# A change to a kernel

A Trainium2 kernel in raw Bass. Each change is traced through the code before it is run; then its result is given, and at the end why.

## The inputs

From the reference program:

~~~python
D_MODEL = 1024
BATCH = 1
SEQ = 1024
DEPTH = 1
GRID_W = 64
CTX_LEN = 256
EPS = 1e-6
ROPE_THETA = 10000.0
Q_BLOCK = 128
BRANCH_WIDTH = D_MODEL // 2
N_BRANCH = 3
DA_HEADS = 4
DA_V_DIM = BRANCH_WIDTH // DA_HEADS
DA_QK_DIM = DA_V_DIM // 2
POOL_WINDOWS = (2, 4, 8, 16)
POOL_GROUPS = 4
POOL_GROUP = BRANCH_WIDTH // POOL_GROUPS
WA_HEAD_DIM = 64
WA_HEADS = BRANCH_WIDTH // WA_HEAD_DIM
WA_KV_HEADS = 2
WA_GROUP = WA_HEADS // WA_KV_HEADS
WA_WINDOW = 128
WA_BLOCK = 128
D_FF = ((8 * D_MODEL + 3 * 256 - 1) // (3 * 256)) * 256
IN_SPLITS = (
    DA_HEADS * 2 * DA_QK_DIM,
    DA_HEADS * 2 * DA_QK_DIM,
    DA_HEADS * DA_V_DIM,
    BRANCH_WIDTH,
    WA_HEADS * WA_HEAD_DIM,
    WA_KV_HEADS * WA_HEAD_DIM,
    WA_KV_HEADS * WA_HEAD_DIM,
    N_BRANCH * D_MODEL,
)
kernel_name = 'hybrid_diffattn_pool_swa_adaln_block'
_drawn_inputs = setup_inputs
def setup_inputs(seed: int = 0) -> dict:
    key = jax.random.key(seed)
    ks = jax.random.split(key, 17)
    def nrm(k, shape, s):
        return jax.random.normal(k, shape, jnp.float32) * s
    return {
        'x': nrm(ks[0], (BATCH, SEQ, D_MODEL), 1.0),
        'c': nrm(ks[1], (BATCH, D_MODEL), 1.0),
        'ctx': nrm(ks[2], (BATCH, CTX_LEN, D_MODEL), 1.0),
        'c_ctx': nrm(ks[3], (D_MODEL,), 1.0),
        'w_ada': nrm(ks[4], (DEPTH, D_MODEL, 6 * D_MODEL), 0.5 * D_MODEL ** -0.5),
        'b_ada': nrm(ks[5], (DEPTH, 6 * D_MODEL), 0.02),
        'norm_g': 1.0 + nrm(ks[6], (DEPTH, 4, D_MODEL), 0.02),
        'w_in': nrm(ks[7], (DEPTH, D_MODEL, IN_WIDTH), D_MODEL ** -0.5),
        'da_lambda': nrm(ks[8], (DEPTH, 4, DA_QK_DIM), 0.1),
        'da_subln_g': 1.0 + nrm(ks[9], (DEPTH, DA_V_DIM), 0.02),
        'pool_w': nrm(ks[10], (DEPTH, POOL_GROUPS, POOL_GROUP, POOL_GROUP), POOL_GROUP ** -0.5),
        'pool_scale': 1.0 + nrm(ks[11], (DEPTH, BRANCH_WIDTH), 0.02),
        'wa_sink': nrm(ks[12], (DEPTH, WA_HEADS), 0.5),
        'w_branch': nrm(ks[13], (DEPTH, N_BRANCH, BRANCH_WIDTH, D_MODEL), BRANCH_WIDTH ** -0.5),
        'w_out': nrm(ks[14], (DEPTH, D_MODEL, D_MODEL), D_MODEL ** -0.5),
        'w_ffn_in': nrm(ks[15], (DEPTH, D_MODEL, 2 * D_FF), D_MODEL ** -0.5),
        'w_ffn_out': nrm(ks[16], (DEPTH, D_FF, D_MODEL), D_FF ** -0.5),
    }
def setup_inputs(seed=0):
    import zlib
    import numpy as np
    out = dict(_drawn_inputs(seed))
    spreads = {}
    factors = {'norm_g': 4.145, 'da_lambda': 5.024, 'da_subln_g': 8.0, 'pool_scale': 8.0, 'wa_sink': 8.0}
    for name, (base, spread) in spreads.items():
        noise = np.random.default_rng([zlib.crc32(name.encode()), seed]).standard_normal(out[name].shape)
        drawn = base * np.exp(spread * noise) if base else spread * noise
        out[name] = jnp.asarray(drawn.astype(out[name].dtype))
    for name, factor in factors.items():
        out[name] = (out[name] * factor).astype(out[name].dtype)
    return out
~~~

## The kernel

This version passes the check below. Parts that the changes do not touch are left out, as marked.

~~~python
import math
from contextlib import ExitStack
import numpy as np
import concourse.bass as bass
from concourse import mybir
F32 = mybir.dt.float32
F32R = mybir.dt.float32r
BF16 = mybir.dt.bfloat16
ALU = mybir.AluOpType
ACT = mybir.ActivationFunctionType
AX = mybir.AxisListType
P = 128
D = 1024
SEQ = 1024
# ... lines 15 to 17 left out
TL = SEQ // P
TT = TOK // P
HALF = 512
NH = SEQ // HALF
GRID_W = 64
EPS = 1e-6
ROPE_THETA = 10000.0
HD = 64
DA_HEADS = 4
DA_V = 128
WA_HEADS = 8
WA_KV = 2
WA_GROUP = WA_HEADS // WA_KV
BW = 512
BC = BW // P
# ... lines 33 to 41 left out
def parts_product(pe, out, stat, mov, first, last, onto=False):
# ... lines 43 to 47 left out
    def __init__(self, eng, sem, base=0):
        self.eng, self.sem, self.base, self.n = eng, sem, base, 0
# ... lines 50 to 54 left out
    def link(self, ins):
        self.did(ins)
        self.settle()
# ... lines 58 to 63 left out
        mm = pe.matmul(out, sl, mh, start=False, stop=last)
# ... lines 65 to 70 left out
def mixer_in(nc, sem, block, banks, io, keep):
    h_hi, h_lo, ident, neg_lam, sub_g = (keep[n] for n in ("h_hi", "h_lo", "ident", "neg_lam", "sub_g"))
# ... lines 73 to 75 left out
    PRODUCTS = 7
    UN = [(c, k) for c in range(3) for k in range(KC)]
# ... lines 78 to 81 left out
    before = lambda kinds, p: sum(PAIRS[i] in kinds for i in range(p))
    assert [len(order[k]) for k in "gru"] == [12, 6, 2]
    with ExitStack() as ctx:
        sb = lambda n, s, d=F32: ctx.enter_context(nc.sbuf_tensor(n, s, d))
# ... lines 86 to 94 left out
        turn = sb("turn", [P, 4, KH, HALF], F32R)
# ... lines 96 to 100 left out
        ring = sb("ring", [P, PRODUCTS, 2, KH, P], F32R)
# ... lines 102 to 127 left out
        LATE = [14, 15, 16, 17]
# ... lines 129 to 136 left out
        rows = spare[0:2, 512:1024].rearrange("p (a n) -> p a n", a=2)
# ... lines 138 to 146 left out
        turned, full_ready, hi_ready, dve = sem("in_turned"), sem("in_full"), sem("in_hi"), sem("in_dve")
# ... lines 148 to 172 left out
        def tiles_of(p):
            if p == 1:
                return [(0, 0)]
            if p and PAIRS[p - 1] == "r":
                n = before("r", p - 1)
                return [(1 + 2 * n, 0), (2 + 2 * n, 1)]
            return []
# ... lines 180 to 401 left out
        def _(act):
# ... lines 403 to 574 left out
            def late_products(p):
# ... lines 576 to 578 left out
                for j in (2, 3):
                    act.wait_ge(late_in[j], 32 + 17 * n + 16)
                    for k in range(KC):
                        ins = act.activation(late_w[j][:, k, :], late_w[j][:, k, :], ACT.Copy, scale=keep["silu_x"][:, k:k + 1])
# ... lines 583 to 627 left out
        def _(pool):
# ... lines 629 to 674 left out
        def _(v):
# ... lines 676 to 691 left out
            def normalise(c):
                a, b = CH[c][0], CH[c][-1] + 1
                v.wait_ge(rs_ready, c + 1)
                ch.link(v.reciprocal(rs[:, a:b], rs[:, a:b]))
                for t in CH[c]:
                    v.tensor_scalar(xt[c][:, t - a, :], xt[c][:, t - a, :], rs[:, t:t + 1], None, ALU.mult).then_inc(xn_ready, 1)
# ... lines 698 to 719 left out
            for i in range(2):
                ins = v.tensor_tensor_reduce(out=lamp[:, i, :], in0=lamv[:, 2 * i, :], in1=lamv[:, 2 * i + 1, :],
# ... lines 722 to 854 left out
            def late_sums(p, j, between=lambda: None):
# ... lines 856 to 870 left out
                for k in range(KC):
                    if k == 2:
                        between()
                    for a, out in enumerate(outs):
                        if k == 0:
                            v.wait_ge(late_in[j + a], 32 + 16 * (n // 4 + 1))
                            ins = v.tensor_scalar(out, late_w[j + a][:, 0, :], silu_x[:, 0:1], None, ALU.mult)
                        else:
                            v.wait_ge(dve, ch.n - (a == 0 or k < KC - 1))
                            ins = v.scalar_tensor_tensor(out=out, in0=late_w[j + a][:, k, :], scalar=silu_x[:, k:k + 1], in1=out,
# ... lines 881 to 922 left out
def load_head_qk(io, sp, h, buffers, landed):
    q, k, ks, _ = buffers
    split = lambda tile, part: io["qk"][tile, part].rearrange("(s d) n -> d s n", d=HD)
    for part, a in ((0, 0), (1, HD)):
# ... lines 927 to 934 left out
def window_buffers(keep):
    q, k, ks, val = keep["head0"]
# ... lines 937 to 940 left out
    for dst, a, part in ((k_st, 0, 0), (k_st, HD, 1), (k_sw, 0, 1), (k_sw, HD, 0)):
# ... lines 942 to 944 left out
        for part, a in ((0, 0), (1, HD)):
            src = io["qk"][8 + 2 * kv + n, part].rearrange("(s d) n -> d s n", d=HD)
            sp.dma_start(qs[n][a:a + HD, :, 0:SEQ].bitcast(F32), src[:, :, 0:SEQ]).then_inc(landed, 16)
def diff(nc, sem, block, banks, io, keep):
    psum, ident, neg_lam, o, ss = keep["psum"], keep["ident"], keep["neg_lam"], keep["o"], keep["o_ss"]
    TILES = DA_HEADS * TL
    LAG_TURN, LAG_AV = 2, 3
    COLS = [(0, HALF), (HALF, HALF), (2 * HALF, TOK - 2 * HALF)]
    with ExitStack() as ctx:
        sb = lambda n, s, d=F32: ctx.enter_context(nc.sbuf_tensor(n, s, d))
# ... lines 955 to 959 left out
        q_st, k_st, k_sw, val = zip(*heads)
        e = [[sb(f"e{b}{s}", [P, TOK]) for s in range(2)] for b in range(2)]
        a = [sb(f"a{b}", [P, TOK]) for b in range(2)]
        at = [sb(f"at{b}", [P, TT, P]) for b in range(2)]
        junk = sb("junk_d", [P, P])
        mx = sb("mx", [P, 2])
        neg_m = sb("neg_m", [P, 2, 2])
        sums = sb("sums", [P, 2, 2])
        rec = sb("rec", [P, 4, 2])
# ... lines 969 to 980 left out
        sc_done, neg_ready, exp_done = ([sem(f"da_{n}{s}") for s in range(2)] for n in ("sc", "neg", "exp"))
        a_ready, av_done, o_ready, sq_done, dve = sem("da_a"), sem("da_av"), sem("da_o"), sem("da_sq"), sem("da_dve")
        turned, free = ([sem(f"da_{n}{b}") for b in range(2)] for n in ("turned", "free"))
# ... lines 984 to 987 left out
        RING = ("low", "high", "last")
        KEYS = {"low": range(0, 4), "high": range(4, 8), "last": range(8, TT)}
        STEPS = TILES + LAG_AV
        def slot(i, what):
            t = i - LAG_TURN
            n = 3 * t + (RING.index(what) if t < TILES else 0)
            return n % 2, n // 2
        @block.sync
        def _(sp):
# ... lines 997 to 1045 left out
        def _(pool):
# ... lines 1047 to 1080 left out
        def _(pe):
            def use(i, what):
                b, used = slot(i, what)
                pe.wait_ge(free[b], used + 1)
                return b, banks[6 + b]
# ... lines 1086 to 1102 left out
            def turn(t, i, what):
                b, bank = use(i, what)
# ... lines 1105 to 1108 left out
            def products(t, bank):
                for k in range(TT):
                    mm = pe.matmul(bank[:, 2 * P:3 * P], at[t % 2][:, k, :], val[t // TL % 2][:, k, :], start=(k == 0), stop=(k == TT - 1))
                return mm
            def step(i):
# ... lines 1114 to 1121 left out
                if 0 <= t < TILES:
                    turn(t, i, "high")
                    bank = turn(t, i, "last")
                elif t >= TILES:
                    _, bank = use(i, "last")
                if t >= 1:
                    for what in RING:
                        b, used = slot(i - 1, what)
# ... lines 1130 to 1135 left out
        def _(act):
# ... lines 1137 to 1143 left out
            def copy_out(i, what):
                b, used = slot(i, what)
                act.wait_ge(turned[b], used + 1)
                tiles, t = KEYS[what], i - LAG_TURN
                act.activation(at[t % 2][:, tiles[0]:tiles[-1] + 1, :],
                               banks[6 + b].rearrange("p (k n) -> p k n", n=P), ACT.Copy).then_inc(free[b], 1)
            def copy_last(i):
                b, used = slot(i, "last")
# ... lines 1152 to 1177 left out
            def step(i):
# ... lines 1179 to 1189 left out
                if i == TL:
                    act.wait_ge(const_in, 48)
                    act.activation(const["mask_r"][:], mask, ACT.Copy).then_inc(const_ready, 1)
                    act.activation(const["ident_r"][:], ident[:], ACT.Copy).then_inc(const_ready, 1)
# ... lines 1194 to 1198 left out
        def _(v):
            def maximum(ch, i, s):
                v.wait_ge(sc_done[s], i + 1)
                ch.link(v.tensor_reduce(mx[:, s:s + 1], psum[:, 3 * s * HALF:3 * s * HALF + TOK], AX.X, ALU.max))
                v.tensor_scalar(neg_m[:, i % 2, s:s + 1], mx[:, s:s + 1], -SCALE, None, ALU.mult).then_inc(neg_ready[s], 1)
            def reciprocals(ch, i):
                for s in range(2):
                    v.wait_ge(exp_done[s], i + 2)
                ch.link(v.reciprocal(rec[:, i % 4, :], sums[:, i % 2, :]))
                ch.link(v.tensor_scalar(c1[:, i % 2:i % 2 + 1], rec[:, i % 4, 1:2], sums[:, i % 2, 0:1], neg_lam[:, 0:1],
                                        ALU.mult, ALU.mult))
            def combine(t):
                if t >= 2:
                    b, used = slot(t - 2 + LAG_TURN, "last")
                    v.wait_ge(turned[b], used + 1)
                v.scalar_tensor_tensor(out=a[t % 2][:], in0=e[t % 2][1][:], scalar=c1[:, t % 2:t % 2 + 1],
                                       in1=e[t % 2][0][:], op0=ALU.mult, op1=ALU.add).then_inc(a_ready, 1)
            v.wait_ge(last["c12"], last["pairs"])
            v.wait_ge(last["c21"], last["pairs"])
            for b in range(2):
                v.sem_inc(free[b], 1)
            v.sem_inc(a_ready, 2)
            ch = Chain(v, dve)
            for i in range(STEPS):
# ... lines 1223 to 1227 left out
                if i < TILES:
                    reciprocals(ch, i)
                if i == TILES:
                    v.wait_ge(const_in, 48)
                    v.tensor_scalar(const["nsink"][:], const["sink"][:], -1.0, None, ALU.mult).then_inc(const_ready, 1)
def load_window_keys(io, sp, kv, dst, w, first, landed):
    k = io["qk"][12]
    for tile, a, part in ((dst[0], 0, 0), (dst[0], HD, 1), (dst[1], 0, 1), (dst[1], HD, 0)):
        sp.dma_start(tile[a:a + HD].bitcast(F32), k[part, kv * HD:(kv + 1) * HD, first:first + w]).then_inc(landed, 16)
def window(nc, sem, block, banks, io, keep):
    psum, ident, y_hi, y_lo = keep["psum"], keep["ident"], keep["y_hi"], keep["y_lo"]
    o_da, ss, sub_g = keep["o"], keep["o_ss"], keep["sub_g"]
    KU = 2 * TL
    UN = WA_KV * KU
    BAND = 3 * P
    KEYS = CTX + BAND
    GROUPS = 2 * BC
    DA_STEPS = [9 + 3 * g for g in range(GROUPS)]
    POOL_STEPS = [7 + 3 * g for g in range(GROUPS)]
    ROW_STEPS = (4, 4, 5, 5)
    with ExitStack() as ctx:
        sb = lambda n, s, d=F32: ctx.enter_context(nc.sbuf_tensor(n, s, d))
# ... lines 1250 to 1256 stand in the diff
        e = [[sb(f"we{b}{s}", [P, KEYS]) for s in range(2)] for b in range(2)]
        pt = [sb("wpt0", [P, 2, KEYS // P, P]), pt1]
        kc1 = keep["wa_kc1"]
        ident_r, mask_r, sink, nsink, pscale = (keep["wa_const"][n] for n in ("ident_r", "mask_r", "sink", "nsink", "pscale"))
        (pw_hi, pw_lo), pw = keep["pw"], keep["wa_pw"]
        row_in_sb = [keep["rows"][:, n, :] for n in range(4)]
# ... lines 1263 to 1271 left out
        first = keep["merge_first"]
        qk_in, v_in, v1_in, rows_in, pw_in = keep["qk_in"], sem("wa_v_in"), sem("wa_v1_in"), sem("wa_rows_in"), sem("wa_pw_in")
        q1_in, kc1_in, k1_in = sem("wa_q1_in"), sem("wa_kc1_in"), [sem(f"wa_k1_in{n}") for n in range(2)]
        ones_ready, sums_read = sem("wa_ones"), sem("wa_sums_read")
        pool_step = sem("wa_pool")
        pw_ready, pooled_ready, late_ready, late_out = sem("wa_pw"), sem("wa_pooled"), sem("wa_late"), sem("wa_late_out")
# ... lines 1278 to 1284 stand in the diff
            return kv, rest // 2, rest % 2
        def tiles_of(u):
            blk = at(u)[1]
            return [0, 1] + [2 + b for b in range(max(blk - 1, 0), min(blk + 2, TL))]
# ... lines 1289 to 1305 stand in the diff
                if i == COND_STEPS[n]:
                    ring["cond", n, 0] = len(ring)
            for n in range(4):
                if i == ROW_STEPS[n]:
                    ring["row", n, 0] = len(ring)
            if i in DA_STEPS:
                ring["da", DA_STEPS.index(i), 0] = len(ring)
        def slot(what, u, part=0):
            n = ring[what, u, part]
            return n % 4, n // 4
        def last_use(b):
            return free[b], max(n // 4 for n in ring.values() if n % 4 == b) + 2
# ... lines 1318 to 1324 stand in the diff
        def _(sp):
            def load_v(kv, landed):
                v = io["vals"][DA_HEADS].rearrange("t p (g d) -> g p t d", g=WA_KV)[kv]
                sp.dma_start(val[kv][:, 2:TT, :], v[:, 0:TL, :]).then_inc(landed, 16)
                sp.dma_start(val[kv][:, 0:2, :], v[:, TL:TT, :]).then_inc(landed, 16)
            sp.wait_ge(*att["cleared"])
            sp.sem_inc(passed, 1)
            load_v(0, v_in)
            for done in ("products", "last_out", "squares"):
                sp.wait_ge(*att[done])
            for i in range(2):
                sp.dma_start(row_in_sb[2 * i], io["b_ada"][0:1, (2 + 3 * i) * D:(3 + 3 * i) * D].to_broadcast([P, D])).then_inc(rows_in, 16)
                sp.dma_start(row_in_sb[2 * i + 1], io["norm_g"][1 + 2 * i:2 + 2 * i, :].to_broadcast([P, D])).then_inc(rows_in, 16)
            sp.wait_ge(*att["late"])
            for n in range(2):
                for part, a in ((0, 0), (1, HD)):
                    src = io["qk"][10 + n, part].rearrange("(s d) n -> d s n", d=HD)
                    for s, y in enumerate((y_hi, y_lo)):
                        sp.dma_start(y[2][a:a + HD, 2 + n, :].bitcast(F32), src[:, s, 0:SEQ]).then_inc(q1_in, 16)
# ... lines 1344 to 1358 left out
        def _(pe):
            def use(what, u, part=0):
                b, used = slot(what, u, part)
                pe.wait_ge(free[b], used + 1)
                return b, banks[4 + b]
            def scores(u):
                kv, blk, pair = at(u)
                if u == 0:
                    pe.wait_ge(qk_in, 16 * (8 + WA_GROUP))
# ... lines 1368 to 1374 left out
                band = tiles_of(u)[2]
                width = (len(tiles_of(u)) - 2) * P
                for s in range(2):
                    if u == 0:
                        for done in att["exps"][s]:
                            pe.wait_ge(*done)
                    else:
                        pe.wait_ge(exp_done[s], u + 1)
                    here = slice(blk * P, (blk + 1) * P)
                    q = (y_hi, y_lo)[s][2][:, 2 + pair, here] if kv else q_st[pair][:, s, here]
                    keys = (kc1[:, 0, :], kc1[:, 1, :]) if kv else (k_st[:, 0:CTX], k_sw[:, 0:CTX])
# ... lines 1386 to 1391 left out
                    if width == BAND:
                        mm = pe.matmul(out.rearrange("p (a n) -> p a n", n=P)[:, sides, :], ident_r[:],
                                       mask_r[:].rearrange("p (a n) -> p a n", n=P)[:, sides, :], start=False, stop=True)
                    else:
                        m0 = (band - 2 - (blk - 1)) * P
# ... lines 1397 to 1406 stand in the diff
            def products(u):
                kv = at(u)[0]
                if u % KU == 0:
                    pe.wait_ge((v_in, v1_in)[kv], 16 * 2)
# ... lines 1411 to 1427 stand in the diff
                for n in range(4):
                    mm = pe.transpose(bank[:, n * P:(n + 1) * P], on[g % 2][:, n, :], ident[:])
                mm.then_inc(turned[b], 1)
            def pool_product(g):
                b, bank = use("pool", g)
# ... lines 1433 to 1435 left out
                parts_product(pe, bank, weight, (y_part(y_hi, 1, g), y_part(y_lo, 1, g)), True, True).then_inc(turned[b], 1)
            def row_sum(n):
# ... lines 1438 to 1440 left out
                b, bank = use("row", n)
                pe.matmul(bank, ones, late_rows[:, n * HALF:(n + 1) * HALF], start=True, stop=True).then_inc(turned[b], 1)
            def cond_sums(part):
                b, bank = use("cond", part)
# ... lines 1445 to 1447 left out
                for n in range(KC):
                    mm = pe.matmul(bank[:, n:n + 1], keep["stage"][part][:, n * P:(n + 1) * P], one[:], start=True, stop=True)
                mm.then_inc(turned[b], 1)
            pe.wait_ge(*att["cleared"])
            pe.sem_inc(passed, 1)
# ... lines 1453 to 1455 left out
            drain["pe"](drain["steps"][1])
            scores(1)
            drain["pe"](drain["steps"][2])
            cond_sums(1)
            for i in range(1, STEPS):
# ... lines 1461 to 1479 stand in the diff
                    if i == ROW_STEPS[n]:
# ... lines 1481 to 1490 stand in the diff
                keys = len(tiles_of(u)) * P
                act.wait_ge(neg_ready[s], u + 1)
                act.wait_ge(sc_done[s], u + 1)
                if u >= 2:
                    b, used = slot("turn", u - 2, len(squares(u - 2)) - 1)
                    act.wait_ge(turned[b], used + 1)
                act.activation(e[u % 2][s][:, 0:keys], psum[:, 2 * s * HALF + CTX:2 * s * HALF + CTX + keys], ACT.Exp, scale=SCALE,
                               bias=neg_m[:, u % 2, s:s + 1], accum_out=sums[:, u % 2, s:s + 1]).then_inc(exp_done[s], 1)
# ... lines 1499 to 1514 stand in the diff
                out = (gate_row, late_row)[n // NH]
                if n == 0:
                    act.wait_ge(cond_done, 2)
                act.activation(out[:, n % NH * HALF:(n % NH + 1) * HALF], banks[4 + b], ACT.Copy).then_inc(sums_read, 1)
                act.wait_ge(sums_read, n + 1)
                act.sem_inc(free[b], 1)
            def da_hi(g):
                b, used = slot("da", g)
                act.wait_ge(turned[b], used + 1)
                act.wait_ge(late_out, 16)
                act.activation(y_part(y_hi, 0, g), banks[4 + b], ACT.Copy, scale=sub_g[:, 0:1]).then_inc(ya_hi_ready, 1)
            def pool_hi(g):
                b, used = slot("pool", g)
                act.wait_ge(turned[b], used + 1)
                act.activation(y_part(y_hi, 1, g), banks[4 + b], ACT.Copy, scale=pscale[:, g // NH:g // NH + 1]).then_inc(pooled_ready, 1)
            act.wait_ge(*att["cleared"])
            act.sem_inc(passed, 1)
            for done in att["exps"]:
                act.wait_ge(*done[0])
            for s in range(2):
                act.sem_inc(exp_done[s], 1)
            for b in range(2):
                act.sem_inc(free[b], 1)
            for i in range(STEPS):
                if i < 2:
                    drain["act"](drain["steps"][i])
                if i < UN:
                    exp(i, 0)
                    exp(i, 1)
                if i == 1:
                    act.sem_inc(free[3], 1)
# ... lines 1546 to 1561 stand in the diff
                for n in range(4):
                    if i == ROW_STEPS[n]:
                        row_copy(n)
                if i in DA_STEPS:
# ... lines 1566 to 1571 stand in the diff
            pool.memset(ones, 1.0).then_inc(ones_ready, 1)
            pool.wait_ge(rows_in, 64)
            ch = Chain(pool, pool_step)
            for i, out in enumerate((gate_row[:], late_row)):
                pool.wait_ge(sums_read, 2 * i + 2)
                ch.link(pool.tensor_tensor(out, out, row_in_sb[2 * i], ALU.add))
                ch.link(pool.tensor_tensor(out, out, row_in_sb[2 * i + 1], ALU.mult))
            pool.sem_inc(late_ready, 1)
            pool.wait_ge(pw_in, 16)
            pool.tensor_copy(pw_hi[:], pw[:]).then_inc(pw_ready, 1)
# ... lines 1582 to 1594 stand in the diff
                kv, blk, pair = at(u)
                keys, head = len(tiles_of(u)) * P, kv * WA_GROUP + 2 * pair + s
                v.wait_ge(sc_done[s], u + 1)
# ... lines 1598 to 1638 stand in the diff
                v.scalar_tensor_tensor(out=y_part(y_lo, 0, g), in0=banks[4 + b], scalar=sub_g[:, 0:1],
                                       in1=y_part(y_hi, 0, g).bitcast(F32), op0=ALU.mult, op1=ALU.subtract).then_inc(free[b], 1)
            def pool_lo(g):
                b, used = slot("pool", g)
                v.wait_ge(pooled_ready, g + 1)
                v.scalar_tensor_tensor(out=y_part(y_lo, 1, g), in0=banks[4 + b], scalar=pscale[:, g // NH:g // NH + 1],
                                       in1=y_part(y_hi, 1, g).bitcast(F32), op0=ALU.mult, op1=ALU.subtract).then_inc(free[b], 1)
            ch = Chain(v, dve)
            v.wait_ge(*att["cleared"])
            v.sem_inc(passed, 1)
            v.memset(one[:], 1.0).then_inc(one_ready, 1)
            v.wait_ge(const_ready, 3)
            for i in range(STEPS):
                if i - 1 in COND_STEPS:
                    n = COND_STEPS.index(i - 1)
                    b, used = slot("cond", n)
                    v.wait_ge(small_in, 32)
                    v.wait_ge(turned[b], used + 1)
                    ins = v.tensor_tensor(m2[:, n * KC:(n + 1) * KC], banks[4 + b][:, 0:KC], bias_t[:, (3 + n) * KC:(4 + n) * KC], ALU.add)
                    ins.then_inc(free[b], 1)
                    v.wait_ge(free[b], used + 2)
                if i - 1 == COND_STEPS[-1]:
                    v.tensor_copy(B2[:], m2[:, 0:KC]).then_inc(cond_done, 1)
                    v.scalar_tensor_tensor(out=A2[:], in0=m2[:, KC:2 * KC], scalar=1.0, in1=norm_t[:, 2, :], op0=ALU.add,
                                           op1=ALU.mult).then_inc(cond_done, 1)
# ... lines 1664 to 1670 stand in the diff
                if i - 1 in DA_STEPS:
# ... lines 1672 to 1697 stand in the diff
    first = {"hi": sem("mg_w0_hi"), "lo": sem("mg_w0_lo"), "acc": sem("mg_acc")}
    def product(pe, i, ks=range(BC)):
        pe.wait_ge(first["lo"], i + 1)
        for k in ks:
            mm = wide_product(pe, [banks[2 * i + n] for n in range(NH)], (w0_hi[:, i, k, :], w0_lo[:, i, k, :]),
                              [(y_hi[i][:, k, n * HALF:(n + 1) * HALF], y_lo[i][:, k, n * HALF:(n + 1) * HALF])
                               for n in range(NH)], k == 0, k == BC - 1)
        if k == BC - 1:
            mm.then_inc(first["acc"], 1)
    def hi(act, i):
        if i == 0:
            act.wait_ge(keep["b_in"][0], 16)
        act.activation(w0_hi[:, i], keep["b_raw"][0][:, i], ACT.Copy).then_inc(first["hi"], 1)
# ... lines 1711 to 1713 left out
    first["product"], first["act"], first["pool"] = product, hi, lo
    keep["merge_first"] = first
def merge(nc, sem, block, banks, io, keep):
    y_hi, y_lo, m = keep["y_hi"], keep["y_lo"], keep["m"]
    psum, first, done = keep["psum"], keep["merge_first"], keep["branches"]
    with ExitStack() as ctx:
        sb = lambda n, s, d=F32: ctx.enter_context(nc.sbuf_tensor(n, s, d))
        w_raw, w_in = keep["b_raw"], keep["b_in"]
        w_hi, w_lo = zip(*[[sb(f"b_{n}{j}", [P, 3, BC, P], F32R) for n in ("hi", "lo")] for j in range(2)])
# ... lines 1723 to 1729 left out
        keep["merge"] = {"rows": (m_ready, KC), "early_rows": (m_ready, KC - 1), "products": (acc_done, 3 * KC),
# ... lines 1731 to 1733 left out
        def _(sp):
            for j in range(2):
                sp.dma_start(keep["stage"][j][:], io["w_out"][j * P:(j + 1) * P, :]).then_inc(keep["o_in"][j], 16)
            sp.wait_ge(*done["rows"])
# ... lines 1738 to 1749 left out
        def _(pe):
            first["product"](pe, 2)
# ... lines 1752 to 1768 left out
        def _(act):
# ... lines 1770 to 1776 left out
        def _(pool):
# ... lines 1778 to 1784 left out
        def _(v):
            ch = Chain(v, dve)
            for t in range(KC):
                out = m[:, t, :]
                v.wait_ge(g_in[t % 2], 16 * (t // 2 + 1))
                for a, i in enumerate(order(t)):
# ... lines 1791 to 1793 left out
                    ins = v.tensor_tensor(out if a == 0 else tmp[:], psum[:, 2 * r * HALF:2 * (r + 1) * HALF],
# ... lines 1795 to 1802 left out
def residual_ffn_in(nc, sem, block, banks, io, keep):
    psum, ident, m, h2, b1_hi, b1_lo = (keep[n] for n in ("psum", "ident", "m", "h2", "b1_hi", "b1_lo"))
    A2, B2, row = keep["A2"], keep["B2"], keep["gate_row"]
    FH = TL // 2
    PRODUCTS = 7
    LAST = TL - 1
    stage = keep["stage"]
    with ExitStack() as ctx:
        sb = lambda n, s, d=F32: ctx.enter_context(nc.sbuf_tensor(n, s, d))
        w_in = keep["o_in"] + [sem(f"rs_w_in{j}") for j in range(2, 6)]
        before, passed, m_first = keep["merge"], sem("rs_passed"), sem("rs_m_first")
        FIRST = (0, 1, 5, 6, 2, 3, 4, 7)
# ... lines 1815 to 1827 left out
        x_ready, xn_ready, turned, full_ready, h_ready, sums_done, dve = (
# ... lines 1829 to 1877 left out
        def sums(i):
            return {1: 2, 2: 1, 4: 3, 5: 4}.get(i)
        def pairs(eng, step, own=1):
# ... lines 1881 to 1887 left out
        def _(sp):
# ... lines 1889 to 1949 left out
        def _(pe):
            BANK = (0, 2, 3, 0, 1, 2, 3)
            ONTO = (3, 5, 6)
            def turn(t):
# ... lines 1954 to 1961 left out
            def product(i, q, ready=lambda k: None):
# ... lines 1963 to 2038 left out
        def _(act):
# ... lines 2040 to 2202 left out
        def _(pool):
# ... lines 2204 to 2268 left out
        def _(v):
            ch = Chain(v, dve)
            def h_parts(t):
                v.wait_ge(full_ready, KC * (t + 1))
                at = (slice(None), slice(None), slice(t * P, (t + 1) * P))
# ... lines 2274 to 2476 left out
PRODUCT_STEPS = FC // 2
STEPS = 7 * PRODUCT_STEPS
RING, F_RAWS, W_RAWS, SECONDS = 6, 4, 6, 4
# ... lines 2480 to 2492 left out
def ffn_out_buffers(nc, sem, io, keep):
    SLOT, FIRST = 4 * HALF, KH
    T = TL // 2
    b = {"slots": [overlay(nc, SLOT * j, f"u_slot{j}", [P, 4, HALF], F32R, "right") for j in range(4)]}
    with ExitStack() as ctx:
        sb = lambda n, s, d=F32: ctx.enter_context(nc.sbuf_tensor(n, s, d))
        first = sb("u_first", [P, KC, SEQ])
        b["slots"] += [sb(f"u_slot{j}", [P, 4, HALF], F32R) for j in range(4, RING)]
        b["x"] = [sb(f"u_x{t}", [P, D]) for t in range(T)]
        b["row"] = sb("late_row", [P, D])
        b["high"], b["low"] = sb("u_high", [P, T, D]), sb("u_low", [P, T, D])
        rest, other = sb("u_chain", [P, PRODUCT_STEPS - FIRST, HALF]), sb("u_other", [P, PRODUCT_STEPS, HALF])
# ... lines 2505 to 2513 left out
        sums = {P5: 0, P6: 1, P7: 2, P3: 3}
# ... lines 2515 to 2525 left out
        rows, half = what
# ... lines 2527 to 2556 left out
        slot = b["slots"][s % RING]
# ... lines 2558 to 2567 left out
        slot = b["slots"][s % RING]
# ... lines 2569 to 2571 left out
        slot = b["slots"][s % RING]
# ... lines 2573 to 2590 left out
def ffn_out(nc, sem, block, banks, io, keep):
    T, AHEAD = TL // 2, 4
    end_of = lambda i: (i + 1) * PRODUCT_STEPS - 1
    b, cuts, before = keep["ffn_out"], keep["ffn_out_cuts"], keep["ffn"]
    low, high, x, row, junk, ss = (b[n] for n in ("low", "high", "x", "row", "junk", "ss"))
# ... lines 2596 to 2601 left out
    X, Y = banks[0:T], banks[T:2 * T]
# ... lines 2603 to 2626 left out
        for n, part in enumerate(LAST_PARTS):
# ... lines 2628 to 2634 left out
        READ = {P6: (copied, T), P3: (copied, 2 * T), P7: (copied, 3 * T)}
# ... lines 2636 to 2679 left out
        def squares(n, rows, ready, count, done):
            for t in range(T):
                act.wait_ge(ready, count + t + 1)
                if t:
                    act.wait_ge(done, t)
                act.activation(junk[:, 0:n], rows(t), ACT.Square, accum_out=ss[:, (8 if n < D else 0) + t:(9 if n < D else 1) + t])\
                   .then_inc(done, 1)
# ... lines 2687 to 2713 left out
        ch = Chain(v, dve)
# ... lines 2715 to 2772 left out
    rows = SEQ // GRID_W
    row = np.repeat(np.arange(rows, dtype=f), GRID_W)
# ... lines 2775 to 2781 left out
    turn = lambda a: np.ascontiguousarray(np.tile(a.T, (2, 1)))
# ... lines 2783 to 2794 left out
    q0, k0, v0, u0 = 0, 512, 1024, 1536
# ... lines 2796 to 2817 left out
def program(nc, io, upto=99):
    with ExitStack() as ctx:
        lasting = lambda name: ctx.enter_context(nc.semaphore(name))
        taken = []
        def sem(name):
            taken.append(nc.alloc_semaphore(name=name))
            return taken[-1]
        tensor = lambda stack, n, s, d=F32, side="left": stack.enter_context(nc.sbuf_tensor(n, s, d, side=side))
        psum = ctx.enter_context(nc.psum_tensor("psum", [P, 8 * HALF], F32))
        banks = [psum[:, i * HALF:(i + 1) * HALF] for i in range(8)]
        keep = {"psum": psum, "silu_x": tensor(ctx, "silu_x", [P, KC]), "ident": tensor(ctx, "ident", [P, P]),
                "neg_lam": tensor(ctx, "neg_lam", [P, 1]), "sub_g": tensor(ctx, "sub_g_sb", [P, 1]),
                "gate_row": tensor(ctx, "gate_row", [P, D]),
                "A2": tensor(ctx, "A2", [P, KC]), "B2": tensor(ctx, "B2", [P, KC])}
# ... lines 2832 to 2845 left out
        both = ctx.enter_context(ExitStack())
# ... lines 2847 to 2862 left out
        rest = keep["gate_row"][:, HALF:]
# ... lines 2864 to 2924 left out
~~~

## The check

Each version is built for the chip and then run in the instruction-level simulator with its race detector on. The run must end, and the outputs must be finite and agree with the reference within bounds. A version can fail by a data race, a semaphore race, a deadlock, NaN or inf, wrong values, a read of memory that it has not written, or a refusal by the build. The simulator fills memory that was never written with NaN and refuses most reads of bytes that still belong to an earlier tile.

## Change 1, to the kernel above

~~~diff
--- before.py
+++ after.py
@@ -1250,7 +1250,7 @@
         q_st, k_st, k_sw = window_buffers(keep)
         on = [sb(f"on{j}", [P, 4, P]) for j in range(2)]
         pt1 = sb("wpt1", [P, 2, KEYS // P, P])
-        o = [sb(f"wo{b}", [P, 2, HD]) for b in range(2)]
+        sb("wgap", [P, 4, HD])
         mx, neg_m, sums, es, rec = (sb("wmx", [P, 2]), sb("wneg_m", [P, 2, 2]), sb("wsums", [P, 2, 2]), sb("wes", [P, 2, 2]),
                                     sb("wrec", [P, 4, 2]))
         val = [sb("wval", [P, TT, HD])[:], keep["wa_val1"][:]]
@@ -1278,7 +1278,8 @@
         ss_ready, root_ready, rms_ready, on_ready, ya_hi_ready = (
             sem(f"wa_{n}") for n in ("ss", "root", "rms", "on", "ya_hi"))
         sc_done, neg_ready, exp_done = ([sem(f"wa_{n}{s}") for s in range(2)] for n in ("sc", "neg", "exp"))
-        es_in_ready, es_ready, o_ready, yc_hi_ready, dve = (sem(f"wa_{n}") for n in ("es_in", "es", "o", "yc_hi", "dve"))
+        es_in_ready, es_ready, av_done, yc_hi_ready, yc_lo_ready, dve = (sem(f"wa_{n}") for n in ("es_in", "es", "av", "yc_hi", "yc_lo", "dve"))
+        rec_ready, norm_ready = sem("wa_rec"), [sem(f"wa_norm{s}") for s in range(2)]
         turned, free = ([sem(f"wa_{n}{b}") for b in range(4)] for n in ("turned", "free"))
         def at(u):
             kv, rest = divmod(u, KU)
@@ -1289,17 +1290,21 @@
         def squares(u):
             todo = [(s, k) for s in range(2) for k in range(len(tiles_of(u)))]
             return [todo[n:n + 4] for n in range(0, len(todo), 4)]
+        def weights_at(u):
+            return pt[u % 2][:].rearrange("p s k n -> p (s k) n")
+        def group(u, part):
+            return weights_at(u)[:, 4 * part:4 * part + len(squares(u)[part]), :]
         STEPS = UN + 3
+        LAST = UN - 1
+        POOL_FROM = 9
         COND_STEPS = (0, 1)
         ring = {}
         for i in range(STEPS):
-            if 0 <= i - 2 < UN:
-                ring["av", i - 2, 0] = len(ring)
             if 0 <= i - 1 < UN:
                 for part in range(len(squares(i - 1))):
                     ring["turn", i - 1, part] = len(ring)
-            if 0 <= i - 3 < UN:
-                ring["out", i - 3, 0] = len(ring)
+            if i - 2 == LAST:
+                ring["av", LAST, 0] = len(ring)
             if i in POOL_STEPS:
                 ring["pool", POOL_STEPS.index(i), 0] = len(ring)
             for n in range(2):
@@ -1318,7 +1323,11 @@
         def final(what, u):
             b, used = slot(what, u)
             return free[b], used + 2
-        keep["branches"] = {"rows": final("out", UN - 1), "ring": [last_use(b) for b in range(4)]}
+        def out_of(u):
+            if u == LAST:
+                return banks[4 + slot("av", LAST)[0]][:, 0:P]
+            return banks[2][:, u % 2 * P:(u % 2 + 1) * P]
+        keep["branches"] = {"rows": final("av", LAST), "ring": [last_use(b) for b in range(4)]}
         def y_part(part, branch, g):
             return part[branch][:, g // NH, g % NH * HALF:(g % NH + 1) * HALF]
         @block.sync
@@ -1397,10 +1406,10 @@
                         mm = pe.matmul(out, ident_r[:], mask_r[:, m0:m0 + width], start=False, stop=True)
                     mm.then_inc(sc_done[s], 1)
             def turn(u):
-                for s in range(2):
-                    pe.wait_ge(exp_done[s], u + 2)
                 for part, todo in enumerate(squares(u)):
                     b, bank = use("turn", u, part)
+                    for s in sorted({s for s, _ in todo}):
+                        pe.wait_ge(norm_ready[s], u + 1)
                     for n, (s, k) in enumerate(todo):
                         mm = pe.transpose(bank[:, n * P:(n + 1) * P], e[u % 2][s][:, k * P:(k + 1) * P], ident[:])
                     mm.then_inc(turned[b], 1)
@@ -1411,17 +1420,16 @@
                 for part in range(len(squares(u))):
                     b, used = slot("turn", u, part)
                     pe.wait_ge(free[b], used + 2)
-                b, bank = use("av", u)
-                tiles = tiles_of(u)
-                for s in range(2):
-                    for n, k in enumerate(tiles):
-                        mm = pe.matmul(bank[:, s * HD:(s + 1) * HD], pt[u % 2][:, s, n, :], val[kv][:, k, :], start=(n == 0),
-                                       stop=(n == len(tiles) - 1))
-                mm.then_inc(turned[b], 1)
-            def out(u):
-                pe.wait_ge(o_ready, u + 1)
-                b, bank = use("out", u)
-                pe.transpose(bank[:, 0:P], o[u % 2][:].rearrange("p s d -> p (s d)"), ident[:]).then_inc(turned[b], 1)
+                if u == LAST:
+                    use("av", u)
+                elif u >= 2:
+                    pe.wait_ge(yc_lo_ready, u - 1)
+                tiles, out = tiles_of(u), out_of(u)
+                for n, k in enumerate(tiles):
+                    for s in range(2):
+                        mm = pe.matmul(out[s * HD:(s + 1) * HD, :], val[kv][:, k, :], weights_at(u)[:, s * len(tiles) + n, :],
+                                       start=(n == 0), stop=(n == len(tiles) - 1))
+                mm.then_inc(av_done, 1)
             def turn_da(g):
                 pe.wait_ge(on_ready, g + 1)
                 b, bank = use("da", g)
@@ -1461,19 +1469,16 @@
                 if 2 <= i < UN:
                     scores(i)
                 if i == UN + 1:
+                    first["product"](pe, 0, range(2, BC))
+                if 0 <= i - 2 < UN:
+                    products(i - 2)
+                if i == UN:
                     for s in range(2):
                         pe.wait_ge(exp_done[s], UN + 1)
                     pe.wait_ge(*final("da", GROUPS - 1))
-                    first["product"](pe, 0)
-                if i == UN + 2:
-                    pe.wait_ge(*final("pool", GROUPS - 1))
-                    first["product"](pe, 1, range(2))
-                if 0 <= i - 2 < UN:
-                    products(i - 2)
+                    first["product"](pe, 0, range(2))
                 if 0 <= i - 1 < UN:
                     turn(i - 1)
-                if 0 <= i - 3 < UN:
-                    out(i - 3)
                 if i in POOL_STEPS:
                     pool_product(POOL_STEPS.index(i))
                 for n in range(4):
@@ -1481,10 +1486,12 @@
                         row_sum(n)
                 if i in DA_STEPS:
                     turn_da(DA_STEPS.index(i))
-            first["product"](pe, 1, range(2, BC))
+            pe.wait_ge(yc_lo_ready, LAST)
+            pe.wait_ge(*final("pool", GROUPS - 1))
+            first["product"](pe, 1)
             for b in range(2):
                 pe.wait_ge(*last_use(b))
-            pe.wait_ge(*final("out", UN - 1))
+            pe.wait_ge(*final("av", LAST))
         @block.scalar
         def _(act):
             def exp(u, s):
@@ -1499,16 +1506,18 @@
             def sinks(u):
                 act.wait_ge(es_in_ready, u + 1)
                 act.activation(es[:, u % 2, :], es[:, u % 2, :], ACT.Exp).then_inc(es_ready, 1)
-            def copy_out(u):
-                b, used = slot("turn", u, 0)
+            def copy_out(u, part):
+                if part >= len(squares(u)):
+                    return
+                b, used = slot("turn", u, part)
                 act.wait_ge(turned[b], used + 1)
-                act.activation(pt[u % 2][:, 0, 0:4, :], banks[4 + b].rearrange("p (k n) -> p k n", n=P), ACT.Copy)\
+                out = group(u, part)
+                act.activation(out, banks[4 + b][:, 0:len(squares(u)[part]) * P].rearrange("p (k n) -> p k n", n=P), ACT.Copy)\
                    .then_inc(free[b], 1)
             def output_hi(u):
                 kv, blk, pair = at(u)
-                b, used = slot("out", u)
-                act.wait_ge(turned[b], used + 1)
-                act.activation(y_hi[2][:, kv * 2 + pair, blk * P:(blk + 1) * P], banks[4 + b][:, 0:P], ACT.Copy).then_inc(yc_hi_ready, 1)
+                act.wait_ge(av_done, u + 1)
+                act.activation(y_hi[2][:, kv * 2 + pair, blk * P:(blk + 1) * P], out_of(u), ACT.Copy).then_inc(yc_hi_ready, 1)
             def row_copy(n):
                 b, used = slot("row", n)
                 act.wait_ge(turned[b], used + 1)
@@ -1546,16 +1555,17 @@
                     drain["act"](drain["steps"][2])
                     act.wait_ge(*att["last_out"])
                     act.sem_inc(free[2], 1)
-                if UN - 2 <= i <= UN:
-                    if i == UN - 2:
-                        act.wait_ge(pooled_ready, GROUPS)
-                    first["act"](act, i - UN + 2)
-                if 0 <= i - 1 < UN:
-                    copy_out(i - 1)
                 if i < UN:
                     sinks(i)
-                if 0 <= i - 3 < UN:
-                    output_hi(i - 3)
+                if 0 <= i - 1 < UN:
+                    copy_out(i - 1, 0)
+                    copy_out(i - 1, 2)
+                if 0 <= i - 2 < UN:
+                    output_hi(i - 2)
+                if UN - 3 <= i < UN:
+                    if i == UN - 3:
+                        act.wait_ge(pooled_ready, GROUPS)
+                    first["act"](act, i - UN + 3)
                 if i == 3:
                     act.wait_ge(ss_ready, 1)
                     act.activation(ss[:], ss[:], ACT.Sqrt).then_inc(root_ready, 1)
@@ -1566,6 +1576,16 @@
                     da_hi(DA_STEPS.index(i))
                 if i in POOL_STEPS:
                     pool_hi(POOL_STEPS.index(i))
+        def sinks(eng, u):
+            kv, blk, pair = at(u)
+            head = kv * WA_GROUP + 2 * pair
+            for s in range(2):
+                eng.wait_ge(neg_ready[s], u + 1)
+            eng.tensor_tensor(es[:, u % 2, :], neg_m[:, u % 2, :], sink[:, head:head + 2], ALU.add).then_inc(es_in_ready, 1)
+        def normalise(eng, u, s):
+            row = e[u % 2][s][:, 0:len(tiles_of(u)) * P]
+            eng.wait_ge(rec_ready, u + 1)
+            eng.tensor_scalar(row, row, rec[:, u % 4, s:s + 1], None, ALU.mult).then_inc(norm_ready[s], 1)
         @block.gpsimd
         def _(pool):
             pool.wait_ge(*att["products"])
@@ -1582,13 +1602,24 @@
             pool.wait_ge(pw_ready, 1)
             pool.tensor_tensor(pw_lo[:], pw[:], pw_hi[:].bitcast(F32), ALU.subtract).then_inc(pw_ready, 1)
             pool.wait_ge(rms_ready, 1)
-            for g in range(GROUPS):
+            def normed(g):
                 if g >= 2:
                     pool.wait_ge(ya_hi_ready, g - 1)
                 nc.gpsimd.tensor_tensor(on[g % 2][:], o_da[:, 4 * g:4 * g + 4, :],
                                         ss[:, 4 * g:4 * g + 4].unsqueeze(2).to_broadcast([P, 4, P]), ALU.mult).then_inc(on_ready, 1)
-            for n in range(3):
-                first["pool"](pool, n)
+            normed(0)
+            normed(1)
+            for u in range(POOL_FROM, UN):
+                sinks(pool, u)
+                for s in range(2):
+                    normalise(pool, u, s)
+                g, rest = divmod(u - 4, 3)
+                if rest == 0 and 2 <= g < GROUPS:
+                    normed(g)
+                if u == UN - 2:
+                    first["pool"](pool, 0)
+            first["pool"](pool, 1)
+            first["pool"](pool, 2)
         @block.vector
         def _(v):
             def maximum(ch, u, s):
@@ -1598,41 +1629,25 @@
                 ch.link(v.tensor_reduce(mx[:, s:s + 1], psum[:, 2 * s * HALF + CTX:2 * s * HALF + CTX + keys], AX.X, ALU.max))
                 v.tensor_scalar(neg_m[:, u % 2, s:s + 1], mx[:, s:s + 1], -SCALE, nsink[:, head:head + 1], ALU.mult, ALU.min)\
                  .then_inc(neg_ready[s], 1)
-            def sinks(u):
-                kv, blk, pair = at(u)
-                head = kv * WA_GROUP + 2 * pair
-                for s in range(2):
-                    v.wait_ge(neg_ready[s], u + 1)
-                v.tensor_tensor(es[:, u % 2, :], neg_m[:, u % 2, :], sink[:, head:head + 2], ALU.add).then_inc(es_in_ready, 1)
             def reciprocals(ch, u):
                 for s in range(2):
                     v.wait_ge(exp_done[s], u + 2)
                 v.wait_ge(es_ready, u + 1)
                 ch.link(v.tensor_tensor(sums[:, u % 2, :], sums[:, u % 2, :], es[:, u % 2, :], ALU.add))
-                ch.link(v.reciprocal(rec[:, u % 4, :], sums[:, u % 2, :]))
-            def output(u):
-                b, used = slot("av", u)
+                v.reciprocal(rec[:, u % 4, :], sums[:, u % 2, :]).then_inc(rec_ready, 1)
+            def copy_out(u, part):
+                b, used = slot("turn", u, part)
                 v.wait_ge(turned[b], used + 1)
+                v.tensor_copy(group(u, part), banks[4 + b].rearrange("p (k n) -> p k n", n=P)).then_inc(free[b], 1)
+            def output_lo(u):
+                kv, blk, pair = at(u)
                 if u == 0:
                     for done in ("last_out", "squares"):
                         v.wait_ge(*att[done])
-                v.tensor_tensor(o[u % 2][:], banks[4 + b][:, 0:P].rearrange("p (s d) -> p s d", s=2),
-                                rec[:, u % 4, :].unsqueeze(2).to_broadcast([P, 2, HD]), ALU.mult).then_inc(o_ready, 1)
-                v.wait_ge(o_ready, u + 1)
-                v.sem_inc(free[b], 1)
-            def copy_out(u, part):
-                b, used = slot("turn", u, part)
-                v.wait_ge(turned[b], used + 1)
-                for n0, s, k0, cnt in split_runs(squares(u)[part]):
-                    ins = v.tensor_copy(pt[u % 2][:, s, k0:k0 + cnt, :],
-                                        banks[4 + b][:, n0 * P:(n0 + cnt) * P].rearrange("p (k n) -> p k n", n=P))
-                ins.then_inc(free[b], 1)
-            def output_lo(u):
-                kv, blk, pair = at(u)
-                b, used = slot("out", u)
                 v.wait_ge(yc_hi_ready, u + 1)
                 here = (slice(None), kv * 2 + pair, slice(blk * P, (blk + 1) * P))
-                v.tensor_tensor(y_lo[2][here], banks[4 + b][:, 0:P], y_hi[2][here].bitcast(F32), ALU.subtract).then_inc(free[b], 1)
+                done = free[slot("av", LAST)[0]] if u == LAST else yc_lo_ready
+                v.tensor_tensor(y_lo[2][here], out_of(u), y_hi[2][here].bitcast(F32), ALU.subtract).then_inc(done, 1)
             def da_lo(g):
                 b, used = slot("da", g)
                 v.wait_ge(ya_hi_ready, g + 1)
@@ -1664,7 +1679,10 @@
                 if i < UN:
                     maximum(ch, i, 0)
                     maximum(ch, i, 1)
-                    sinks(i)
+                    if i < POOL_FROM:
+                        sinks(v, i)
+                if 0 <= i - 3 < UN:
+                    output_lo(i - 3)
                 if i == 3:
                     v.wait_ge(*att["squares"])
                     v.tensor_scalar(ss[:], ss[:], 1.0 / DA_V, EPS, ALU.mult, ALU.add).then_inc(ss_ready, 1)
@@ -1672,26 +1690,16 @@
                     da_lo(DA_STEPS.index(i - 1))
                 if i - 1 in POOL_STEPS:
                     pool_lo(POOL_STEPS.index(i - 1))
-                if 0 <= i - 2 < UN:
-                    output(i - 2)
+                if i < UN:
+                    reciprocals(ch, i)
+                if i < POOL_FROM:
+                    for s in range(2):
+                        normalise(v, i, s)
                 if 0 <= i - 1 < UN:
-                    for part in range(1, len(squares(i - 1))):
-                        copy_out(i - 1, part)
+                    copy_out(i - 1, 1)
                 if i == 3:
                     v.wait_ge(root_ready, 1)
                     v.reciprocal(ss[:], ss[:]).then_inc(rms_ready, 1)
-                if 0 <= i - 3 < UN:
-                    output_lo(i - 3)
-                if i < UN:
-                    reciprocals(ch, i)
-def split_runs(todo):
-    runs = []
-    for n, (s, k) in enumerate(todo):
-        if runs and runs[-1][1] == s:
-            runs[-1][3] += 1
-        else:
-            runs.append([n, s, k, 1])
-    return runs
 def merge_first(nc, sem, banks, keep):
     w0_hi, w0_lo = keep["w0_parts"]
     y_hi, y_lo = keep["y_hi"], keep["y_lo"]
~~~

### Trace

1. Hunks in order.
- Buffers: `o` becomes an unused `wgap` of 4·64 = 256 floats, as before, so later addresses stay.
- Semaphores: `o_ready` goes; `av_done`, `yc_lo_ready`, `rec_ready` and `norm_ready[s]` come.
- Ring: slots "av" (except for `LAST` = 31) and "out" go. `out_of(u)` is `banks[2][:, u%2*P:...]`, or a ring bank for u = 31.
- PE: `turn` waits on `norm_ready`; `products` writes the transposed result directly; `out` goes; the first merge products move.
- ACT: copies parts 0 and 2, reads `out_of(u)`, and runs the merge hi parts at steps 29 to 31.
- Pool: takes `sinks` and `normalise` from u = 9, with `normed(g)` spread between them.
- DVE: normalises u < 9, copies part 1, and runs `output_lo` after the maxima. `split_runs` goes.

2. Shapes of the new product. `val[kv][:, k, :]` is stationary, K=128 by M=64, and the weights move 128 columns. The result is [64, 128] at partitions 0 or 64, for s = 0 or 1. The two open groups lie in quadrants 0-1 and 2-3, so the `start` of one does not clear the bits of the other. Legal as the printed lines show.

3. Weight layout. Block 0 has 4 tiles, giving 8 squares in parts 4,4. A middle block has 5 tiles, giving 10 squares in parts 4,4,2. `group(u, part)` starts at 4·part, and the product reads index `s*len(tiles)+n`. For 5 tiles, s=1 and n=0 give index 5, and square 5 of `todo` is (1,0). They agree. ACT copies parts 0 and 2, the latter 2·128 columns wide; DVE copies part 1, always full.

4. Is `e` normalised before it is turned, and is it safe from overwriting? `reciprocals` waits for `exp_done[s] >= u+2`, then increments `rec_ready`. `normalise` waits for `rec_ready >= u+1`, and `turn` for `norm_ready[s] >= u+1`. `exp(u+2)` waits for `turned` of the last part of u. `sums`, `rec` and `e` are all covered by that chain.

5. Handover at u = 9. Pool `sinks(9)` waits for `neg_ready[s] >= 10`, after DVE `maximum(9)`. DVE's `sinks(8)` was consumed earlier, because `reciprocals(8)` waited for `es_ready >= 9`. `neg_m[u%2]` is rewritten at u+2, after DVE has waited for `es_ready >= u+1`, which follows Pool's read. For `norm_ready`, Pool's increment 10 follows `rec_ready >= 10`, and DVE issues that reciprocal after its own `normalise(8)`; the Trainium skill calls that queue strict FIFO.

6. Can the new waits lock? At step 10:
- DVE `output_lo(7)` needs `output_hi(7)` (ACT step 9), which needs `products(7)` (PE step 9).
- `products(8)` needs `free` from the copies of 8 (ACT and DVE step 9) and `yc_lo_ready >= 7`, given by `output_lo(6)` at DVE step 9.
- Pool at u=10 runs `normed(2)`, waiting for `ya_hi_ready >= 1` from ACT step 9. In general `normed(g)` at u = 3g+4 needs ACT step 3g+3.
No cycle appears.

7. Ring. Step 1 gives turn(0) slots 1 and 2 and cond 1 slot 3, as `free[2]` and `free[3]` expect. Step 4 takes three turns and two rows; the fifth slot reuses the first turn's bank, released by ACT's `copy_out(3, 0)` before `row_copy`. At i = 33 "av" for 31 is placed and used, and `output_lo(31)` at i = 34 releases it. `final("av", LAST)` matches.

8. Merge products. Product 0 (banks 0 and 1) begins at i = 32 after `exp_done >= 33`, and continues at i = 33; nothing else writes those banks. Product 1 (banks 2 and 3) comes after `yc_lo_ready >= 31`, which covers u = 0 to 30. The placement of `w0_parts`, which ACT now writes one step earlier, is left out.

9. Now bank 2. `maximum` reads `psum[:, 2*s*HALF+CTX : ...+keys]`; for s=1 with 5 tiles that is columns 1280 to 1919. Bank 2 is columns 1024 to 1535, so scores occupy its columns 256 to 511 and `out_of(u)` its columns 0 to 255. The bytes are disjoint, and re-use by column half is ordered by `yc_lo_ready >= u-1`. The quadrants are all the same, though: scores cover 128 partitions, and products cover 0-63 and 64-127.

10. Does anything hold `products(i-2)` away from the readers of scores(i)? Take i = 10. PE issues `scores(10)`, whose s=1 group increments `sc_done[1]`. DVE `maximum(10,1)` may then read bank 2. PE next runs `products(8)`, whose waits are `free` for the turns of 8 (copied at step 9) and `yc_lo_ready >= 7` (DVE step 9). None follows `maximum(10,1)` or `exp(10,1)`. Both conditions may already hold when `scores(10)` ends, so TensorE writes bank 2 while VectorE reads it. The `exp_done` wait appears only in `scores(11)`, one step later.

11. The readers against each other. At step 10 ACT `exp(10,1)` reads bank 2 after `neg_ready[1]`. DVE, having given that increment, does `sinks` only for i < 9, so it goes to `output_lo(7)`, reading bank 2 after `yc_hi_ready >= 8` from ACT step 9. Nothing orders this against `exp(10,1)`. The Trainium skill's PSUM page says that two engines in one bank and quadrant collide even at disjoint columns, reads against reads included, and that the guard must be by bank. Earlier, the av result had its own ring bank with `turned` and `free`; those waits went with the slot.

12. Remaining: y_hi[2] for kv=1 holds q until `scores(u)` has read it, and `output_hi(u)` follows `av_done`, so that is ordered. `output_hi(0)` no longer follows the wait on `att["squares"]`, which now stands only in `output_lo(0)`; what those squares touch and which engine runs them is left out.

13. Weighing. Values, counts and progress trace cleanly, so F, D and C look unlikely. The fault found is unordered access of TensorE, VectorE and ScalarE to bank 2, from step 2 on and at every step after. If conflicts are judged by bank, as the check's race class suggests, it would be met early. The doubt is whether disjoint columns in one bank are reported. The forecast is a PSUM bank conflict.

Verdict before the run: it fails with a data race (chance of passing: 37 in 100).

### Result

The version failed with a data race.

~~~text
PsumBankConflict: PSUM bank conflict (core 0): DVE READ(psum) and the earlier PE WRITE(psum) both use PSUM bank 2, partitions 0-31, and nothing orders them: the earlier instruction is PE instruction #3637 and engine DVE is only synchronized with PE instructions through #3630.
Prior Instruction I-8714 :  PE Matmult out=[dt.float32@psum_set+1024:[[4096, 64], [1, 128]]] in=[dt.float32@wpt0_set+384:[[1280, 128], [1, 128]], dt.float32@wval_set+192:[[640, 128], [1, 64]]] start_tensor_calc=False stop_tensor_calc=True tile_size=(128, 64) tile_position=(0, 0) 
Current Instruction I-10988 : DVE TensorReduce wait:S[wa_sc1]>=3 out=[dt.float32@wmx_set+1:[[2, 128], [1, 1]]] in=[dt.float32@psum_set+1280:[[4096, 128], [1, 640]]] op=AluOpType.max axis=AxisListType.X  update:S[wa_dve]++1
~~~

## Trying a fix

Steps 9 to 11 found this fault. The message's PE Matmult, writing `psum+1024` from `wpt0` and `wval`, is `products(0)`. The DVE TensorReduce, waiting `wa_sc1>=3` and reading from 1280, is `maximum(2, 1)`. A repair must give each av result a guarded ring bank.

~~~diff
--- before.py
+++ after.py
@@ -1279,5 +1279,5 @@
             sem(f"wa_{n}") for n in ("ss", "root", "rms", "on", "ya_hi"))
         sc_done, neg_ready, exp_done = ([sem(f"wa_{n}{s}") for s in range(2)] for n in ("sc", "neg", "exp"))
-        es_in_ready, es_ready, av_done, yc_hi_ready, yc_lo_ready, dve = (sem(f"wa_{n}") for n in ("es_in", "es", "av", "yc_hi", "yc_lo", "dve"))
+        es_in_ready, es_ready, yc_hi_ready, dve = (sem(f"wa_{n}") for n in ("es_in", "es", "yc_hi", "dve"))
         rec_ready, norm_ready = sem("wa_rec"), [sem(f"wa_norm{s}") for s in range(2)]
         turned, free = ([sem(f"wa_{n}{b}") for b in range(4)] for n in ("turned", "free"))
@@ -1301,9 +1301,9 @@
         ring = {}
         for i in range(STEPS):
+            if 0 <= i - 2 < UN:
+                ring["av", i - 2, 0] = len(ring)
             if 0 <= i - 1 < UN:
                 for part in range(len(squares(i - 1))):
                     ring["turn", i - 1, part] = len(ring)
-            if i - 2 == LAST:
-                ring["av", LAST, 0] = len(ring)
             if i in POOL_STEPS:
                 ring["pool", POOL_STEPS.index(i), 0] = len(ring)
@@ -1325,7 +1325,5 @@
             return free[b], used + 2
         def out_of(u):
-            if u == LAST:
-                return banks[4 + slot("av", LAST)[0]][:, 0:P]
-            return banks[2][:, u % 2 * P:(u % 2 + 1) * P]
+            return banks[4 + slot("av", u)[0]][:, 0:P]
         keep["branches"] = {"rows": final("av", LAST), "ring": [last_use(b) for b in range(4)]}
         def y_part(part, branch, g):
@@ -1421,8 +1419,5 @@
                     b, used = slot("turn", u, part)
                     pe.wait_ge(free[b], used + 2)
-                if u == LAST:
-                    use("av", u)
-                elif u >= 2:
-                    pe.wait_ge(yc_lo_ready, u - 1)
+                b, _ = use("av", u)
                 tiles, out = tiles_of(u), out_of(u)
                 for n, k in enumerate(tiles):
@@ -1430,5 +1425,5 @@
                         mm = pe.matmul(out[s * HD:(s + 1) * HD, :], val[kv][:, k, :], weights_at(u)[:, s * len(tiles) + n, :],
                                        start=(n == 0), stop=(n == len(tiles) - 1))
-                mm.then_inc(av_done, 1)
+                mm.then_inc(turned[b], 1)
             def turn_da(g):
                 pe.wait_ge(on_ready, g + 1)
@@ -1487,5 +1482,4 @@
                 if i in DA_STEPS:
                     turn_da(DA_STEPS.index(i))
-            pe.wait_ge(yc_lo_ready, LAST)
             pe.wait_ge(*final("pool", GROUPS - 1))
             first["product"](pe, 1)
@@ -1517,5 +1511,8 @@
             def output_hi(u):
                 kv, blk, pair = at(u)
-                act.wait_ge(av_done, u + 1)
+                if u == 0:
+                    act.wait_ge(*att["squares"])
+                b, used = slot("av", u)
+                act.wait_ge(turned[b], used + 1)
                 act.activation(y_hi[2][:, kv * 2 + pair, blk * P:(blk + 1) * P], out_of(u), ACT.Copy).then_inc(yc_hi_ready, 1)
             def row_copy(n):
@@ -1647,5 +1644,5 @@
                 v.wait_ge(yc_hi_ready, u + 1)
                 here = (slice(None), kv * 2 + pair, slice(blk * P, (blk + 1) * P))
-                done = free[slot("av", LAST)[0]] if u == LAST else yc_lo_ready
+                done = free[slot("av", u)[0]]
                 v.tensor_tensor(y_lo[2][here], out_of(u), y_hi[2][here].bitcast(F32), ALU.subtract).then_inc(done, 1)
             def da_lo(g):
@@ -1682,6 +1679,4 @@
                     if i < POOL_FROM:
                         sinks(v, i)
-                if 0 <= i - 3 < UN:
-                    output_lo(i - 3)
                 if i == 3:
                     v.wait_ge(*att["squares"])
@@ -1698,4 +1693,6 @@
                 if 0 <= i - 1 < UN:
                     copy_out(i - 1, 1)
+                if 0 <= i - 2 < UN:
+                    output_lo(i - 2)
                 if i == 3:
                     v.wait_ge(root_ready, 1)
~~~

Each av result now has a ring bank: PE waits on `free`, ACT on `turned`, and DVE, after ACT, gives `free` back. Bank 2 holds only scores. The new risk is a lock: a pool, row or da slot may reuse the av bank of its own step, so `output_lo(i - 2)` now runs in DVE step i, ahead of the next maxima. Left-out lines, such as the placement of `w0_parts`, may still hide a second fault. Chance of passing: 77 in 100.

The patched version passed the check.

The run confirms that guarded ring banks end the conflict; the version was not run on a chip. The patch cures the fault. It gives up the change's use of bank 2, and with it the ring without av slots for u = 0 to 30 and the place of `output_lo` after the maxima; the transposed product and the earlier normalisation stay. "A repair must give" overstates: waits between every pair in bank 2 would also serve. "Bank 2 holds only scores" is false: `first["product"](pe, 1)` writes `banks[2]` later. The added `att["squares"]` wait rests on left-out lines, and neither it nor the move of `output_lo` was tested alone.

## Why change 1 failed

The deciding rule is the one on the Trainium skill's PSUM page: guard by bank × quadrant, not by address, so disjoint columns give no protection. Before the change, each av result had a ring bank of its own, guarded by `turned` and `free`.

A chip would be harmed, by that page: `PSUM_COLLISION`, status 1004 and wrong reads when the two overlap in time.

The trace in hindsight. Steps 9 and 10 decided it: the shared bank, then the missing order between `products(i-2)` and `maximum(i,1)`. Step 10 worked it at i = 10; the message meets it at step 2, as step 13 foresaw.

Step 12 is false in saying that the wait on `att["squares"]` "now stands only in `output_lo(0)`". It also stands in the sync queue and in the vector loop at `i == 3`.

Step 13 is false in "at every step after": product 31 goes to a ring bank, so the last bank-2 product of the weights is `products(30)` at step 32.

The result settles the doubt over disjoint columns. Step 11's second pair, `exp` against `output_lo` in bank 2, was not reported; the patched version has moved the product out of that bank. Steps 8 and 12 left parts open on lines left out, and the pass of the patched version, which adds an `att["squares"]` wait to `output_hi(0)`, does not show whether that wait was needed.

To carry over. When a change moves a product into unused columns of a PSUM bank that another stream uses, check that waits, direct or through other engines, order every two accesses by different engines to that bank and quadrant, since disjoint columns protect nothing.
